# A change to a kernel

A Trainium2 kernel in Tile. Each change is traced through the code before it is run; then its result is given, and at the end why.

## The inputs

From the reference program:

~~~python
D_MODEL = 1024
BATCH = 1
SEQ = 512
DEPTH = 2
WINDOWS = (128, 512, 2048)
DILATIONS = (1, 4, 16)
N_GROUPS = 3
HEADS_PER_GROUP = 8
HEAD_DIM = 128
N_ATTN_HEADS = N_GROUPS * HEADS_PER_GROUP
ATTN_OUT_WIDTH = HEADS_PER_GROUP * HEAD_DIM
QKV_WIDTH = N_GROUPS * 3 * HEADS_PER_GROUP * HEAD_DIM
NUM_BUCKETS = 32
MAX_DISTANCE = 2048
LRU_WIDTH = D_MODEL
LRU_BLOCKS = 4
LRU_BLOCK_WIDTH = LRU_WIDTH // LRU_BLOCKS
LRU_CONV_WIDTH = 4
LRU_C = 8.0
D_FF = 3 * D_MODEL
FFN_CONV_WIDTH = 3
RMS_EPS = 1e-6
NEG_INF = -1e30
N_ATTN_LAYERS = (DEPTH + 1) // 2
N_LRU_LAYERS = DEPTH // 2
CHUNK = 64
Q_BLOCK = 128
N_MEM = 256
EPS = 1e-6
DA_HEADS = 4
DA_DIM = 64
DA_VDIM = 2 * DA_DIM
SB_HEADS = 4
SB_DIM = 64
MLA_HEADS = 4
MLA_NOPE = 64
MLA_ROPE = 32
MLA_V = 64
MLA_Q_RANK = 256
MLA_KV_RANK = 128
ROPE_THETA = 10000.0
MAX_DISTANCE_2 = 128
MEM_HEADS = 4
MEM_DIM = 64
D_FF_2 = 4 * D_MODEL
MIX_WIDTH = DA_HEADS * DA_VDIM + SB_HEADS * SB_DIM + MLA_HEADS * MLA_V
def setup_inputs(seed=0):
    out = dict(first_inputs(seed))
    for name, value in second_inputs(seed + 1).items():
        if name != "x":
            out[name + "_2"] = value
    return out
def setup_inputs(seed=0):
    import zlib
    import numpy as np
    out = dict(_drawn_inputs(seed))
    spreads = {}
    factors = {'lru_ga_b': 8.0,
     'lru_gx_b': 8.0,
     'rel_bias_2': 4.768,
     'mix_norm_g_2': 8.0,
     'da_q_norm_g_2': 8.0,
     'da_k_norm_g_2': 8.0,
     'da_lambda_2': 5.4,
     'da_subln_g_2': 8.0,
     'sb_out_g_2': 8.0,
     'mla_cq_norm_g_2': 8.0,
     'mla_ckv_norm_g_2': 8.0,
     'mla_q_norm_g_2': 8.0,
     'mla_k_norm_g_2': 8.0,
     'mla_out_g_2': 8.0,
     'memx_norm_g_2': 8.0,
     'mem_norm_g_2': 8.0,
     'mem_q_norm_g_2': 8.0,
     'mem_k_norm_g_2': 8.0,
     'ffn_norm_g_2': 6.582}
    for name, (base, spread) in spreads.items():
        noise = np.random.default_rng([zlib.crc32(name.encode()), seed]).standard_normal(out[name].shape)
        drawn = base * np.exp(spread * noise) if base else spread * noise
        out[name] = __import__('jax').numpy.asarray(drawn.astype(out[name].dtype))
    for name, factor in factors.items():
        out[name] = (out[name] * factor).astype(out[name].dtype)
    return out
~~~

## The kernel

This version passes the check below. Parts that the changes do not touch are left out, as marked.

~~~python
import math
from contextlib import ExitStack
import numpy as np
import concourse.bass as bass
import concourse.tile as tile
from concourse import mybir
from concourse.masks import make_identity
F32 = mybir.dt.float32
F32R = mybir.dt.float32r
I32 = mybir.dt.int32
AF = mybir.ActivationFunctionType
ALU = mybir.AluOpType
# ... lines 13 to 15 left out
S = 512
D = 1024
P = 128
NT = S // P
KD = D // P
NEG = -1e30
# ... lines 22 to 24 left out
def pipe(gens):
    live = []
    for g in gens:
        live.append(g)
        live = [x for x in live if next(x, 0) is None]
        yield
    while live:
        live = [x for x in live if next(x, 0) is None]
        yield
def chain(*gens):
    for g in gens:
        yield from g
def chain_list(*lists):
    return [g for l in lists for g in l]
def weave(*streams):
    live = list(streams)
    while live:
        live = [(g, n) for g, n in live if all([next(g, 0) is None for _ in range(n)])]
def halves(n, step):
    return [(i, min(n, i + step)) for i in range(0, n, step)]
class Net:
    def __init__(self, ctx, tc, a):
# ... lines 47 to 50 left out
        self.raws = pool("raws", 3)
        self.ws = pool("ws", 5)
        self.nrm = pool("nrm", 2)
# ... lines 54 to 56 left out
        self.ident = self.const.tile([P, P], F32, name="ident")
        make_identity(nc, self.ident)
        self.ones = self.const.tile([P, 1], F32, name="ones")
        nc.gpsimd.memset(self.ones, 1.0)
        self.x = self.const.tile([P, NT, D], F32, name="x")
        self.hT = self.const.tile([P, 2, KD, S], F32R, name="hT")
# ... lines 63 to 67 left out
        self.n = 0
        self.last_gelu = None
    def nm(self, s):
        self.n += 1
        return f"{s}_{self.n}"
    def bank(self):
# ... lines 74 to 92 stand in the diff
        mm(out, sh, ml, start=False, stop=False)
        mm(out, sl, mh, start=False, stop=last)
    def split_to(self, dst, src, hi=None):
        self.nc.scalar.copy(dst[:, 0], src)
        self.nc.vector.tensor_sub(dst[:, 1], src, dst[:, 0].bitcast(F32))
    def bcast_row(self, vec, n=D, tag="gb", pool=None):
        g = (pool or self.nrm).tile([P, n], F32, tag=tag, name=self.nm("gb"))
        self.nc.sync.dma_start(g, hbm(vec, 0, [[0, P], [1, n]]))
        return g
    def rsqrt(self, ss, scale, shape, tag):
        nc = self.nc
        t = self.tiny.tile([P, 4] + shape, F32, tag=tag, name=self.nm("rs"))
        v, y, nm, b = (t[:, i] for i in range(4))
        if shape[0] <= 1:
            nc.vector.tensor_scalar(v, ss, scale, EPS, op0=ALU.mult, op1=ALU.add)
            nc.gpsimd.tensor_tensor(y, v, self.mhalf[:, :shape[0]], op=ALU.pow)
        else:
            nc.scalar.activation(v, ss, AF.Ln, bias=self.eps, scale=scale)
            nc.vector.tensor_scalar(nm, ss, -0.5 * scale, -0.5 * EPS, op0=ALU.mult, op1=ALU.add)
# ... lines 112 to 114 left out
            nc.vector.scalar_tensor_tensor(y, b, 1.5, y, op0=ALU.add, op1=ALU.mult)
        return y
    def rms(self, src, n=D):
        nc = self.nc
        scr = self.nrm.tile([P, n], F32, tag="scr", name=self.nm("sq"), bufs=1)
        ss = self.tiny.tile([P, 1], F32, tag="ss", name=self.nm("ss"))
        nc.scalar.activation(scr, src, AF.Square, accum_out=ss)
        return self.rsqrt(ss, 1.0 / n, [1], "rs1")
    def to_T(self, src, dst, t):
        nc = self.nc
        for h in range(2):
            b = self.tbank()
            for j in range(4):
                k = 4 * h + j
                nc.tensor.transpose(b[:, j * P:(j + 1) * P], src[:, k * P:(k + 1) * P], self.ident)
            bv = b.rearrange("p (k c) -> p k c", k=4)
            self.split_to(dst[:, :, 4 * h:4 * h + 4, t * P:(t + 1) * P], bv)
    def prenorm(self, t, gb, dst=None, src=None):
        src = self.x[:, t] if src is None else src
        rstd = self.rms(src)
        xn = self.nrm.tile([P, D], F32, tag="xn", name=self.nm("xn"))
        self.nc.vector.scalar_tensor_tensor(xn, src, rstd, gb, op0=ALU.mult, op1=ALU.mult)
        yield
        yield
        self.to_T(xn, self.hT if dst is None else dst, t)
    def postnorm(self, y, t, gb):
        rstd = self.rms(y)
        self.nc.vector.scalar_tensor_tensor(y, y, rstd, gb, op0=ALU.mult, op1=ALU.mult)
        eng = self.nc.gpsimd if t < NT - 1 else self.nc.vector
        eng.tensor_add(self.x[:, t], self.x[:, t], y)
    def after(self, t):
        if self.next_g is None:
            self.nc.sync.dma_start(self.out[t * P:(t + 1) * P], self.x[:, t])
            return
        if self.next_gb is None:
            self.next_gb = self.bcast_row(self.next_g)
        yield from self.prenorm(t, self.next_gb)
    def up(self, out, w, cols=(0, S)):
        c0, c1 = cols
# ... lines 154 to 181 left out
    def toeplitz_view(self, scratch, L, h0, nh, c0, n):
        H = scratch.shape[1]
        return hbm(scratch, h0 * L + c0, [[H * L - 1, P], [L, nh], [1, n]])
    def attn(self, l):
        a, nc = self.a, self.nc
        Wq, Wo = a["attn_w_qkv"][0], a["attn_w_o"][0]
        SC = 128 ** -0.5
        hT = self.hT
        with ExitStack() as cx:
# ... lines 191 to 194 left out
            one = cx.enter_context(self.tc.tile_pool(name="at_c", bufs=1))
            sm = cx.enter_context(self.tc.tile_pool(name="at_s", bufs=2))
            scr = []
            LS = (383, 255, 255)
            def setup():
# ... lines 200 to 202 left out
                for g in range(3):
                    oh = self.nrm.tile([P, D], F32, tag="xn", name=self.nm("oh"))[:33, :LS[g]]
                    nc.sync.dma_start(oh, a[f"c_oh{g}"])
                    scr.append(self.dram.tile([P, 8, LS[g]], F32, name=f"tz{g}"))
                    self.toeplitz(lambda h, g=g: tb[:, g * 8 + h:g * 8 + h + 1], oh, LS[g], 8, scr[g],
                                  lambda: self.nrm.tile([P, D], F32, tag="scr", name=self.nm("fz"), bufs=1))
# ... lines 209 to 211 left out
            def qk_evac(dst, b, g, scale):
                src = b if g == 0 else b.rearrange("p (u r) -> p r u", r=4)
# ... lines 214 to 218 left out
            def proj(hp, g):
                base = g * 3072 + hp * 256
# ... lines 221 to 224 left out
                if hp == 0 and g == 0:
                    ws = [self.w_in(Wq, c) for _, c, _ in jobs]
                    bs = [self.bank() for _ in jobs]
# ... lines 228 to 258 left out
            def bias(hp):
# ... lines 260 to 262 left out
            def scores(hp, g):
# ... lines 264 to 266 left out
                for i in range(2):
                    h = 2 * hp + i
                    if g == 0:
                        p = self.nrm.tile([P, D], F32, tag=("xn", "gb")[i], name=self.nm("p0"))
                        bs = [self.bank(), self.bank()]
                        spans = [(0, 0, 1, 0, P), (1, 0, 2, P, 256), (2, 1, 2, 384, 256), (3, 1, 2, 640, 256)]
                        stat = ST[hp][0][:, i]
                    else:
                        p = p12.tile([P, S], F32, tag="p12", name=self.nm("p"))
                        bs = [self.bank()]
# ... lines 277 to 279 left out
                    nm = sm.tile([P, 4], F32, tag="nm", name=self.nm("nm"), bufs=4)
                    for t, bi, nk, o, n in spans:
                        bo = o - 384 * bi
                        k0 = (t + 1 - nk) * P
# ... lines 284 to 385 left out
    def ffn1(self, l, fill=None):
        a, nc = self.a, self.nc
        W1, W2 = a["ffn_w_up"][l], a["ffn_w_down"][l]
        NF, CH = 24, 4
        with ExitStack() as cx:
            acts = cx.enter_context(self.tc.tile_pool(name=f"ff1_{l}", bufs=8))
            tmp = cx.enter_context(self.tc.tile_pool(name=f"ff1t_{l}", bufs=3))
            one = cx.enter_context(self.tc.tile_pool(name=f"ff1c_{l}", bufs=1))
# ... lines 394 to 397 left out
            A = {}
# ... lines 399 to 405 left out
            def up_evac(f, bg, bv):
# ... lines 407 to 410 left out
                A[f] = acts.tile([P, 2, S], F32R, tag="act", name=self.nm("act"))
                self.split_to(A[f], g)
            def ups(fs, split=False):
                if split:
                    ws = [(self.w_in(W1, f * P), self.w_in(W1, (NF + f) * P)) for f in fs]
                    bs = [(self.bank(), self.bank()) for f in fs]
# ... lines 417 to 429 left out
            def down(c, first, last):
                def tail(t, h, b):
                    ys = yacc[:, t, h * 512:(h + 1) * 512]
                    if first:
                        nc.scalar.copy(ys, b)
                    else:
                        nc.vector.tensor_add(ys, ys, b)
                ks = list(range(c * CH, c * CH + CH))
# ... lines 438 to 489 left out
    def lru(self, l):
        a, nc = self.a, self.nc
        Win, Wo = a["lru_w_in"][0], a["lru_w_out"][0]
        with ExitStack() as cx:
            acts = cx.enter_context(self.tc.tile_pool(name="lru_a", bufs=8))
            xcs = cx.enter_context(self.tc.tile_pool(name="lru_x", bufs=4))
            tmp = cx.enter_context(self.tc.tile_pool(name="lru_t", bufs=2))
            one = cx.enter_context(self.tc.tile_pool(name="lru_c", bufs=1))
# ... lines 498 to 516 left out
            def xb(js, split=False):
                if split:
                    ws = [self.w_in(Win, j * P) for j in js]
                    bs = [self.bank() for j in js]
# ... lines 521 to 530 left out
            def gates(n):
# ... lines 532 to 534 left out
                for d in range(2):
                    j = 2 * n + d
                    th = []
                    for i in range(2):
# ... lines 539 to 543 left out
                        nc.scalar.activation(th[i], b, AF.Tanh, bias=hb[:, i, j:j + 1], scale=0.5)
# ... lines 545 to 547 left out
                    nc.scalar.activation(t, th[0], AF.Tanh, bias=c2, scale=c2)
                    nc.scalar.activation(y, th[0], AF.Exp, bias=c4, scale=c4)
                    nc.vector.tensor_scalar(t, t, -1.0, 0.0, op0=ALU.mult, op1=ALU.max)
                    nc.scalar.activation(y, y, AF.Copy, bias=0.5, scale=0.5)
                    nc.scalar.activation(dd, t, AF.Copy, bias=1.0)
                    nc.vector.tensor_mul(e, dd, y)
                    nc.vector.scalar_tensor_tensor(y, e, -2.0, y, op0=ALU.add, op1=ALU.mult)
                    nc.vector.tensor_mul(e, t, y)
                    nc.scalar.activation(e, e, AF.Copy, bias=1.0, scale=2.0)
                    nc.scalar.activation(t, t, AF.Sqrt)
                    bb = th[1]
                    nc.vector.scalar_tensor_tensor(bb, bb, 1.0, XC[j], op0=ALU.add, op1=ALU.mult)
                    nc.vector.tensor_mul(t, t, y)
                    nc.vector.tensor_mul(bb, bb, t)
                    nc.vector.tensor_tensor_scan(HS[:, j], e, bb, 0.0, op0=ALU.mult, op1=ALU.add)
            A = {}
            def gb(j):
                b = self.bank()
                self.up(b, self.w_in(Win, D + j * P))
                g = tmp.tile([P, S], F32, tag="g", name=self.nm("g"), bufs=2)
                nc.scalar.activation(g, b, AF.Gelu_apprx_tanh)
                nc.vector.scalar_tensor_tensor(g, HS[:, j], -1.0, g, op0=ALU.mult, op1=ALU.mult)
                A[j] = acts.tile([P, 2, S], F32R, tag="act", name=self.nm("gh"))
                self.split_to(A[j], g)
# ... lines 572 to 578 left out
            gb(0)
            gates(3)
            for j in range(1, 8):
                gb(j)
            yt = one.tile([P, NT, D], F32, name="lru_y", tag="hsy")
            self.out_proj(Wo, A, lambda t: yt[:, t], gpost)
    def out_proj(self, W, A, yt, gpost, mid=None):
        nc = self.nc
        def tail(t, h, b, last):
            ys = yt(t)[:, h * 512:(h + 1) * 512]
            if not last:
                nc.scalar.copy(ys, b)
            else:
                nc.vector.tensor_add(ys, ys, b)
        self.down(W, range(4), A, lambda *k: tail(*k, False))
        if mid is not None:
            mid()
        self.down_last(W, range(4, 8), A, lambda *k: tail(*k, True), lambda t: self.postnorm(yt(t), t, gpost))
    def setup2(self, pool):
        a, nc = self.a, self.nc
        L = 639
        self.da_scr = self.dram.tile([P, 8, L], F32, name="da_scr")
        tb = pool.tile([32, 8], F32, name="tb2")
        nc.sync.dma_start(tb, a["rel_bias_2"])
        oh = self.nrm.tile([P, D], F32, tag="xn", name=self.nm("oh"))[:32, :L]
# ... lines 604 to 614 stand in the diff
        nc.sync.dma_start(self.rope, a["c_rope"].rearrange("(t p) c f -> p t c f", p=P))
    def lnexp_tables(self):
        with ExitStack() as cx:
            if self.last_gelu is not None:
                cx.enter_context(self.tc.issue_after(self.last_gelu.ins))
            self.nc.scalar.preload_act_table_set("natural_log_exp_and_others")
        self.lnexp = True
    def small_cols(self, l):
        a, nc = self.a, self.nc
        rows = self.nrm.tile([P, D], F32, tag="xn", name=self.nm("rows"))[:10, :P]
# ... lines 625 to 628 left out
        for r, (v, m) in enumerate(vec):
            nc.sync.dma_start(rows[r:r + 1].rearrange("o (m c) -> o m c", m=m), hbm(v, 0, [[1, 1], [0, m], [1, P // m]]))
        b = self.tbank()
        nc.tensor.transpose(b[:, :10], rows, self.ident[:10, :10])
# ... lines 633 to 639 left out
        self.gc, self.g2 = c, g
        lp = self.nrm.tile([P, D], F32, tag="xn", name=self.nm("lp"))
# ... lines 642 to 649 left out
        nc.vector.tensor_scalar(sm[:, 5:6], sm[:, 4:5], -self.lam_init, None, op0=ALU.add)
        self.neglam = sm[:, 5:6]
    def head_rstd(self, src, nh, dh, tag):
        nc = self.nc
        sq = self.nrm.tile([P, D], F32, tag="scr", name=self.nm("hsq"), bufs=1)[:, :nh * dh].rearrange("p (h d) -> p h d", h=nh)
        ss = self.tiny.tile([P, nh], F32, tag=f"hss{nh}", name=self.nm("hss"))
        nc.scalar.activation(sq, src, AF.Square)
        nc.vector.reduce_sum(ss, sq, axis=AX.X)
        return self.rsqrt(ss, 1.0 / dh, [nh], f"hrs{nh}")
    def proj_tok(self, W, c0, width, consume):
        nk = 2 if width > 256 else 4
        ws = []
        def tok(t):
            if not ws:
                ws.extend(self.w_rows(W, k, nk, c0, width) for k in range(0, KD, nk))
            b = self.bank()
            for k in range(KD):
                w = ws[k // nk]
                self.mm3(b[:, :width], self.hT[:, 0, k, t * P:(t + 1) * P], self.hT[:, 1, k, t * P:(t + 1) * P],
                         w[:, 0, k % nk], w[:, 1, k % nk], k == 0, k == KD - 1)
            yield
            yield from consume(t, b)
        return [tok(t) for t in range(NT)]
    def exp_rows(self, p, stat, w):
        nm = self.tiny.tile([P, 1], F32, tag="nmax", name=self.nm("nmax"), bufs=8)
        self.nc.vector.tensor_scalar(nm, stat[:, 0:1], -1.0, None, op0=ALU.mult)
        self.nc.scalar.activation(p, p, AF.Exp, bias=nm, accum_out=stat[:, 1:2])
# ... lines 677 to 684 left out
    def o_scaled(self, b, nh, dh, c, pool, tag, bufs):
        nc = self.nc
        sq = self.nrm.tile([P, D], F32, tag="scr", name=self.nm("osq"), bufs=1)[:, :nh * dh].rearrange("p (h d) -> p h d", h=nh)
        ss = self.tiny.tile([P, 4], F32, tag="oss", name=self.nm("oss"))
        bv = b[:, :nh * dh].rearrange("p (h d) -> p h d", h=nh)
        nc.scalar.activation(sq, bv, AF.Square)
        nc.vector.reduce_sum(ss, sq, axis=AX.X)
        if c is not None:
            nc.vector.tensor_mul(ss, ss, c)
            nc.vector.tensor_mul(ss, ss, c)
        f = self.rsqrt(ss, 1.0 / dh, [4], "ors")
        if c is not None:
            nc.vector.tensor_mul(f, f, c)
        on = pool.tile([P, nh * dh], F32, tag=tag, name=self.nm("on"), bufs=bufs)
        nc.vector.tensor_mul(on.rearrange("p (h d) -> p h d", h=nh), bv, f[:, :, None].to_broadcast([P, nh, dh]))
        return on
    def y_write(self, on, nb, gcol, kb, i):
        nc = self.nc
        b = self.tbank()
        for j in range(nb):
            nc.tensor.transpose(b[:, j * P:(j + 1) * P], on[:, j * P:(j + 1) * P], self.ident)
        bv = b[:, :nb * P].rearrange("p (k c) -> p k c", k=nb)
        hi = self.hT[:, 0, kb:kb + nb, i * P:(i + 1) * P]
        nc.scalar.activation(hi, bv, AF.Copy, scale=gcol)
        nc.vector.scalar_tensor_tensor(self.hT[:, 1, kb:kb + nb, i * P:(i + 1) * P], bv, gcol, hi.bitcast(F32),
                                       op0=ALU.mult, op1=ALU.subtract)
    def mem_kv(self, l):
        a, nc = self.a, self.nc
        W = a["w_mem_kv_2"][l]
        gb = self.bcast_row(a["mem_norm_g_2"][l])
        mT = []
        def norm(t):
            m = self.raws.tile([P, D], F32, tag="raw", name=self.nm("mem"))
            nc.sync.dma_start(m, a["mem_2"][0, t * P:(t + 1) * P])
            mt = self.ws.tile([P, 2, KD, P], F32R, tag="w", name=self.nm("mT"))
            mT.append(mt)
            yield from self.prenorm(0, gb, dst=mt, src=m)
        yield from pipe(norm(t) for t in range(2))
        bs = [self.bank(), self.bank()]
        for k in range(0, KD, 2):
            w = self.w_rows(W, k, 2, 0)
            for t in range(2):
                for kk in range(2):
                    self.mm3(bs[t], mT[t][:, 0, k + kk], mT[t][:, 1, k + kk], w[:, 0, kk], w[:, 1, kk],
                             k + kk == 0, k + kk == KD - 1)
            yield
        for t in range(2):
            b = bs[t]
            kv = b[:, :256].rearrange("p (h d) -> p h d", h=4)
            r = self.head_rstd(kv, 4, 64, "m")
            kn = self.nrm.tile([P, D], F32, tag="xn", name=self.nm("kn"))[:, :256]
# ... lines 736 to 739 left out
            for j in range(2):
                nc.tensor.transpose(b2[:, j * P:(j + 1) * P], kn[:, j * P:(j + 1) * P], self.ident)
            nc.vector.tensor_copy(self.kTm[:, :, t * P:(t + 1) * P], b2[:, :256].rearrange("p (j c) -> p j c", j=2))
    def mix(self, l):
        a, nc = self.a, self.nc
        W, Wo = a["w_in_2"][l], a["w_out_2"][l]
        with ExitStack() as cx:
            one = cx.enter_context(self.tc.tile_pool(name=f"mx_c_{l}", bufs=1))
            b8 = cx.enter_context(self.tc.tile_pool(name=f"mx_b8_{l}", bufs=2))
            pTs = cx.enter_context(self.tc.tile_pool(name=f"mx_pt_{l}", bufs=3))
            ons = cx.enter_context(self.tc.tile_pool(name=f"mx_on_{l}", bufs=2))
            QS = one.tile([P, 2, 2, S], F32, name=self.nm("QS"), tag="QS")
            QZ = one.tile([P, 4, 2, S], F32, name=self.nm("QZ"), tag="b16")
            for q in (QZ, QS):
                nc.gpsimd.memset(q[64:128, :, 0], 0.0)
                nc.gpsimd.memset(q[0:64, :, 1], 0.0)
            gqk = one.tile([P, 2, 96], F32, name=self.nm("gqk"))
            weave((self.mem_kv(l), 1))
            self.small_cols(l)
            xd = self.dram.tile([S, D], F32, name=self.nm("xd"))
            for t in range(NT):
                nc.sync.dma_start(xd[t * P:(t + 1) * P], self.x[:, t])
            nc.sync.dma_start(gqk[:, 0], hbm(a["mla_q_norm_g_2"][l], 0, [[0, P], [1, 96]]))
            nc.sync.dma_start(gqk[:, 1], hbm(a["mla_k_norm_g_2"][l], 0, [[0, P], [1, 96]]))
# ... lines 764 to 773 stand in the diff
                qn = self.nrm.tile([P, D], F32, tag="xn", name=self.nm("qn"))[:, :512]
                nc.vector.tensor_mul(qn.rearrange("p (h d) -> p h d", d=64), bv, r[:, :, None].to_broadcast([P, 8, 64]))
                yield
                b2 = self.tbank()
                for h in range(4):
                    nc.tensor.transpose(b2[:, h * P:(h + 1) * P], qn[:, h * P:(h + 1) * P], self.ident)
                bt = b2.rearrange("p (h c) -> p h c", h=4)
                c = slice(t * P, (t + 1) * P)
                if q:
                    nc.scalar.activation(QZ[0:64, :, 0, c], bt[0:64], AF.Copy, scale=g2[0:64, 0:1])
                    nc.vector.tensor_scalar(QZ[64:128, :, 1, c], bt[64:128], g2[64:128, 0:1], None, op0=ALU.mult)
                else:
                    nc.scalar.copy(kT[:, :, c], bt)
            def v_evac(t, b):
                nc.scalar.copy(V[:, t], b)
                yield
            def sv_evac(t, b):
                nc.scalar.copy(VS[:, t], b[:, :256])
                nc.vector.tensor_copy(CQ[:, t], b[:, 256:])
                yield
            def ck_evac(t, b):
                nc.scalar.copy(CK[:, t], b[:, 32:192])
                yield
            def sb_proj(j):
                b = self.bank()
                self.up(b, self.w_in(W, 1536 + j * P))
                yield
                if j < 2:
                    nc.scalar.activation(QS[0:64, j, 0], b[0:64], AF.Copy, scale=0.125)
                    nc.vector.tensor_scalar(QS[64:128, j, 1], b[64:128], 0.125, None, op0=ALU.mult)
                else:
                    nc.scalar.copy(KS[:, j - 2], b)
# ... lines 806 to 809 left out
                for k in range(i + 1):
                    nc.tensor.matmul(o[:, oc:oc + dv], pT[:, k * P:(k + 1) * P], v(k), start=(k == 0), stop=(k == i))
            def da(i, h):
                w = (i + 1) * P
                if h == 0:
# ... lines 815 to 828 stand in the diff
                yield
                r = self.tiny.tile([P, 1], F32, tag="dar", name=self.nm("dar"))
                nc.vector.reciprocal(r, sc[:, h, 1, 1:2])
                nc.vector.scalar_tensor_tensor(r, r, sc[:, h, 0, 1:2], self.neglam, op0=ALU.mult, op1=ALU.mult)
                nc.vector.scalar_tensor_tensor(p[:, 0, :w], p[:, 1, :w], r, p[:, 0, :w], op0=ALU.mult, op1=ALU.add)
                yield from pv(o, h * P, p[:, 0], i, lambda k: V[:, k, h * P:(h + 1) * P], P)
                if h == 3:
                    yield
# ... lines 837 to 846 stand in the diff
                    O["s", i] = self.bank()
# ... lines 848 to 873 stand in the diff
                sq = self.nrm.tile([P, D], F32, tag="scr", name=self.nm("csq"), bufs=1)
                nc.scalar.activation(sq[:, :256], CQ[:, t], AF.Square, accum_out=ss[:, 0:1])
                nc.scalar.activation(sq[:, :128], CK[:, t, :128], AF.Square, accum_out=ss[:, 1:2])
                nc.scalar.activation(sq[:, :32], CK[:, t, 128:], AF.Square, accum_out=ss[:, 2:3])
                nc.vector.tensor_scalar(ss[:, 0:1], ss[:, 0:1], 0.5, None, op0=ALU.mult)
                r = self.rsqrt(ss[:, 0:2], 1.0 / 128, [2], "crs")
                nc.vector.tensor_scalar(xn[:, :256], CQ[:, t], r[:, 0:1], None, op0=ALU.mult)
                nc.vector.tensor_scalar(xn[:, 256:384], CK[:, t, :128], r[:, 1:2], None, op0=ALU.mult)
                yield
                b2 = self.tbank()
                cT = self.nrm.tile([P, 2, 4, P], F32R, tag="gb", name=self.nm("cT"))
                for j in range(3):
                    nc.tensor.transpose(b2[:, j * P:(j + 1) * P], xn[:, j * P:(j + 1) * P], self.ident)
                for j in range(3):
                    bj = b2[:, j * P:(j + 1) * P]
                    nc.scalar.activation(cT[:, 0, j], bj, AF.Copy, scale=gc[:, 5 + j:6 + j])
                    nc.vector.scalar_tensor_tensor(cT[:, 1, j], bj, gc[:, 5 + j:6 + j], cT[:, 0, j].bitcast(F32),
                                                   op0=ALU.mult, op1=ALU.subtract)
                yield
                bq, bk = self.bank(), self.bank()
                for k in range(2):
                    self.mm3(bq[:, :384], cT[:, 0, k], cT[:, 1, k], wq[:, 0, k], wq[:, 1, k], k == 0, k == 1)
                self.mm3(bk, cT[:, 0, 2], cT[:, 1, 2], wk[:, 0, 0], wk[:, 1, 0], True, True)
# ... lines 897 to 900 left out
                sq = self.nrm.tile([P, D], F32, tag="scr", name=self.nm("msq"), bufs=1)
# ... lines 902 to 907 left out
                nc.vector.tensor_scalar(s2[:, 4:8], s2[:, 4:8], ss[:, 2:3], None, op0=ALU.add)
                r2 = self.rsqrt(s2, 1.0 / 96, [8], "mrs")
                nc.vector.tensor_mul(MQ[:, t], bqv, r2[:, 0:4, None].to_broadcast([P, 4, 96]))
                nc.vector.tensor_mul(MK[:, t, :, :64], bkv[:, :, :64], r2[:, 4:8, None].to_broadcast([P, 4, 64]))
                nc.vector.tensor_mul(MK[:, t, :, 64:], CK[:, t, None, 128:].to_broadcast([P, 4, 32]),
                                     r2[:, 4:8, None].to_broadcast([P, 4, 32]))
                nc.scalar.copy(MV[:, t], bkv[:, :, 64:])
            MT = {}
            def mla_rope(i):
                x = (MQ, MK)[i]
                for t in range(NT):
                    nc.vector.tensor_mul(x[:, t], x[:, t], gqk[:, i, None].to_broadcast([P, 4, 96]))
                cs = [self.rope[:, :, None, j].to_broadcast([P, NT, 4, 16]) for j in range(2)]
                T = self.nrm.tile([P, D], F32, tag="xn", name=self.nm("rp")).rearrange(
                    "p (n t h f) -> p n t h f", n=4, t=NT, h=4)
                x1, x2 = x[:, :, :, 64:80], x[:, :, :, 80:96]
                v = nc.vector
                v.tensor_mul(T[:, 0], x1, cs[0])
                v.tensor_mul(T[:, 1], x2, cs[1])
                v.tensor_mul(T[:, 2], x2, cs[0])
# ... lines 928 to 934 stand in the diff
                    for t in range(NT):
                        nc.tensor.transpose(b[:96, t * P:(t + 1) * P], x[:, t, h], self.ident)
                    if i == 0:
                        nc.scalar.activation(MT[i][:96, h], b[:96], AF.Copy, scale=96 ** -0.5)
                    else:
                        nc.vector.tensor_copy(MT[i][:96, h], b[:96])
                    yield
            def mla(i, h):
                w = (i + 1) * P
                if h == 0:
                    O["m", i] = self.bank()
                    SC["m", i] = self.tiny.tile([P, 4, 2], F32, tag="mst", name=self.nm("mst"))
                o, sc = O["m", i], SC["m", i]
                b = self.bank()
                nc.tensor.matmul(b[:, :w], MT[0][:96, h, i * P:(i + 1) * P], MT[1][:96, h, :w], start=True, stop=True)
                p = self.nrm.tile([P, D], F32, tag=("gb", "xn")[h % 2], name=self.nm("mp"))
                nc.vector.tensor_tensor_reduce(out=p[:, :w], in0=b[:, :w], in1=self.cmask[:, 512 - w:],
                                               op0=ALU.add, op1=ALU.max, scale=1.0, scalar=-3e38,
                                               accum_out=sc[:, h, 0:1])
                self.exp_rows(p[:, :w], sc[:, h], w)
                yield
                yield from pv(o, h * 64, p, i, lambda k: MV[:, k, h], 64)
                if h == 3:
                    yield
                    c = self.tiny.tile([P, 4], F32, tag="mc", name=self.nm("mc"))
                    nc.vector.reciprocal(c, sc[:, :, 1])
# ... lines 961 to 1024 stand in the diff
        self.next_g, self.next_gb = self.gains[1], None
        QZ = [b_qz[:, i * 512:(i + 1) * 512].rearrange("p (j m c) -> p j m c", j=2, m=2) for i in range(2)]
        for q in QZ:
            nc.gpsimd.memset(q[64:128, :, 0], 0.0)
            nc.gpsimd.memset(q[0:64, :, 1], 0.0)
        oTs = [b_o[:, i * 512:(i + 1) * 512].rearrange("p (w j c) -> p w j c", w=2, j=2) for i in range(2)]
        wo = []
        def consume(t, b):
            if not wo:
                wo.extend(self.w_rows(Wo, 0, 2, h * 512) for h in range(2))
# ... lines 1035 to 1040 left out
            for j in range(2):
                nc.tensor.transpose(b2[:, j * P:(j + 1) * P], qn[:, j * P:(j + 1) * P], self.ident)
            bt = b2[:, :256].rearrange("p (j c) -> p j c", j=2)
            qz = QZ[t % 2]
            nc.scalar.activation(qz[0:64, :, 0], bt[0:64], AF.Copy, scale=self.g2[0:64, 1:2])
            nc.vector.tensor_scalar(qz[64:128, :, 1], bt[64:128], self.g2[64:128, 1:2], None, op0=ALU.mult)
# ... lines 1047 to 1049 left out
            bs = [self.bank(), self.bank()]
            for h in range(4):
                nc.tensor.matmul(bs[h // 2][:, (h % 2) * 256:(h % 2) * 256 + 256], qz[:, h // 2, h % 2],
                                 self.kTm[:, h // 2], start=True, stop=True)
            for j in range(2):
                nc.vector.reduce_max(sc[:, 0, 2 * j:2 * j + 2], bs[j].rearrange("p (h k) -> p h k", h=2), axis=AX.X)
            nc.vector.tensor_scalar(sc[:, 0], sc[:, 0], -1.0, None, op0=ALU.mult)
            for h in range(4):
                nc.scalar.activation(p[:, h], bs[h // 2][:, (h % 2) * 256:(h % 2) * 256 + 256], AF.Exp,
                                     bias=sc[:, 0, h:h + 1], accum_out=sc[:, 1, h:h + 1])
            yield
            o = self.bank()
            for j in range(2):
                b3 = self.tbank()
                for i in range(4):
                    nc.tensor.transpose(b3[:, i * P:(i + 1) * P],
                                        p[:, 2 * j + i // 2, (i % 2) * P:(i % 2 + 1) * P], self.ident)
# ... lines 1067 to 1076 left out
            on = b_n[:, 256:512]
            nc.vector.tensor_mul(on.rearrange("p (h d) -> p h d", h=4), o[:, :256].rearrange("p (h d) -> p h d", h=4),
# ... lines 1079 to 1081 left out
            for j in range(2):
                nc.tensor.transpose(b4[:, j * P:(j + 1) * P], on[:, j * P:(j + 1) * P], self.ident)
# ... lines 1084 to 1094 left out
    def ffn2(self, l):
        a, nc = self.a, self.nc
        W1, W2 = a["w_ff1_2"][l], a["w_ff2_2"][l]
        NF, CH = 32, 4
        with self.tc.tile_pool(name=f"ff2_{l}", bufs=8) as acts, \
                self.tc.tile_pool(name=f"ff2t_{l}", bufs=3) as tmp, self.tc.tile_pool(name=f"ff2w_{l}", bufs=2) as ws2:
            A = {}
            def up_evac(f, b):
# ... lines 1103 to 1105 left out
                A[f] = acts.tile([P, 2, S], F32R, tag="act", name=self.nm("act"))
                self.split_to(A[f], r)
            def ups(fs, split=False):
                if split:
                    ws = [self.w_in(W1, f * P) for f in fs]
                    bs = [self.bank() for f in fs]
# ... lines 1112 to 1122 left out
            def down(c, first, last):
                def tail(t, h, b):
                    xs = self.x[:, t, h * 512:(h + 1) * 512]
                    nc.vector.tensor_add(xs, xs, b)
                ks = list(range(c * CH, c * CH + CH))
# ... lines 1128 to 1139 left out
    def down_gen(self, W, ks, A, tail):
        for h in range(2):
            bs = [self.bank() for t in range(NT)]
            for i, k in enumerate(ks):
                if i % 2 == 0:
                    w = self.w_rows(W, k, 2, h * 512)
                for t in range(NT):
                    self.mm3(bs[t], A[k][:, 0, t * P:(t + 1) * P], A[k][:, 1, t * P:(t + 1) * P],
                             w[:, 0, i % 2], w[:, 1, i % 2], i == 0, i == len(ks) - 1)
                yield
            for t in range(NT):
                tail(t, h, bs[t])
    def down(self, W, ks, A, tail):
        weave((self.down_gen(W, ks, A, tail), 1))
    def down_last(self, W, ks, A, tail, post=None, pool=None):
        ws = [[self.w_rows(W, k, 2, h * 512, pool=pool if h else None) for k in ks[::2]] for h in range(2)]
        def tok(t):
            bs = []
# ... lines 1158 to 1170 left out
        weave((pipe(tok(t) for t in range(NT)), 1))
# ... lines 1172 to 1177 left out
        net.next_g, net.next_gb = a[gains[stages[0]]][layer[stages[0]]], None
        for t in range(NT):
            tc.nc.sync.dma_start(net.x[:, t], a["x"][0, t * P:(t + 1) * P])
        weave((pipe(net.after(t) for t in range(NT)), 1))
# ... lines 1182 to 1244 left out
_OUTS = [((1, S, D), 'float32')]
def kernel(**inputs):
# ... lines 1247 to 1255 left out
    shape, dtype = _OUTS[0]
# ... lines 1257 to 1261 left out
~~~

## The check

Each version is built for the chip and then run in the instruction-level simulator with its race detector on. The run must end, and the outputs must be finite and agree with the reference within bounds. A version can fail by a data race, a semaphore race, a deadlock, NaN or inf, wrong values, a read of memory that it has not written, or a refusal by the build. The simulator fills memory that was never written with NaN and refuses most reads of bytes that still belong to an earlier tile. Tile gives a tile its slot at its first write; tiles of one tag take their slots in the order in which the code first writes them, while other ready work may be reordered; a deadlock over slots is found when the kernel is built.

## Change 1, to the kernel above

~~~diff
--- before.py
+++ after.py
@@ -74,19 +74,19 @@
         return self.ps.tile([P, 512], F32, tag="acc", name=self.nm("acc"), bufs=6)
     def tbank(self):
         return self.ps.tile([P, 512], F32, tag="tr", name=self.nm("tr"), bufs=2)
-    def weight(self, src, shape, pool=None):
+    def weight(self, src, shape, pool=None, tag="w"):
         nc = self.nc
         a, b = shape
         raw = self.raws.tile([P, a, b], F32, tag="raw", name=self.nm("raw"), padded_shape=[P, 1024 // b, b])
         nc.sync.dma_start(raw, src)
-        w = (pool or self.ws).tile([P, 2, a, b], F32R, tag="w", name=self.nm("w"), padded_shape=[P, 2, 1024 // b, b])
+        w = (pool or self.ws).tile([P, 2, a, b], F32R, tag=tag, name=self.nm("w"), padded_shape=[P, 2, 1024 // b, b])
         nc.scalar.copy(w[:, 0], raw)
         nc.vector.tensor_sub(w[:, 1], raw, w[:, 0].bitcast(F32))
         return w
     def w_in(self, W, c0, width=P):
         return self.weight(W[:, c0:c0 + width].rearrange("(k p) c -> p k c", p=P), (W.shape[0] // P, width))
-    def w_rows(self, W, k0, nk, c0, width=512, pool=None):
-        return self.weight(W[k0 * P:(k0 + nk) * P, c0:c0 + width].rearrange("(k p) c -> p k c", p=P), (nk, width), pool)
+    def w_rows(self, W, k0, nk, c0, width=512, **k):
+        return self.weight(W[k0 * P:(k0 + nk) * P, c0:c0 + width].rearrange("(k p) c -> p k c", p=P), (nk, width), **k)
     def mm3(self, out, sh, sl, mh, ml, first, last):
         mm = self.nc.tensor.matmul
         mm(out, sh, mh, start=first, stop=False)
@@ -604,11 +604,11 @@
         nc.sync.dma_start(oh, a["c_ohda"])
         self.toeplitz(lambda h: tb[:, h:h + 1], oh, L, 8, self.da_scr,
                       lambda: self.nrm.tile([P, D], F32, tag="scr", name=self.nm("fz"), bufs=1))
-        self.smask = pool.tile([P, 512], F32, name="smask")
+        self.smask = pool.tile([P, P], F32, name="smask")
         self.cmask = pool.tile([P, 512], F32, name="cmask")
         nc.gpsimd.memset(self.smask, 0.0)
         nc.gpsimd.memset(self.cmask, 0.0)
-        nc.gpsimd.affine_select(out=self.smask[:, 384:], in_=self.smask[:, 384:], pattern=[[-1, P]], base=-1,
+        nc.gpsimd.affine_select(out=self.smask, in_=self.smask, pattern=[[-1, P]], base=-1,
                                 channel_multiplier=1, compare_op=ALU.is_ge, fill=NEG)
         nc.gpsimd.memset(self.cmask[0:64, 448:], NEG)
         self.rope = pool.tile([P, NT, 2, 16], F32, name="rope")
@@ -764,10 +764,15 @@
             gc, g2 = self.gc, self.g2
             kT = b8.tile([P, 4, S], F32, tag="b8", name=self.nm("kT"))
             V = b8.tile([P, NT, 512], F32, tag="b8", name=self.nm("V"))
-            KS = one.tile([P, 2, S], F32, name=self.nm("KS"), tag="KS")
-            VS = one.tile([P, NT, 256], F32, name=self.nm("VS"), tag="VS")
+            KV = one.tile([P, 2048], F32, name=self.nm("KV"), tag="KV")
+            KS = KV[:, :1024].rearrange("p (j c) -> p j c", j=2)
+            VS = KV[:, 1024:].rearrange("p (t c) -> p t c", t=NT)
             CQ = one.tile([P, NT, 256], F32, name=self.nm("CQ"), tag="CQ")
             CK = one.tile([P, NT, 160], F32, name=self.nm("CK"), tag="CK")
+            MV = CQ.rearrange("p t (h d) -> p t h d", h=4)
+            xf = self.x.rearrange("p t d -> p (t d)")
+            MQ = xf[:, :1536].rearrange("p (t h d) -> p t h d", t=NT, h=4)
+            MK = xf[:, 1536:3072].rearrange("p (t h d) -> p t h d", t=NT, h=4)
             def da_norm(t, b, q):
                 bv = b.rearrange("p (h d) -> p h d", d=64)
                 r = self.head_rstd(bv, 8, 64, "d")
@@ -815,14 +820,13 @@
                     O["d", i] = self.bank()
                     SC["d", i] = self.tiny.tile([P, 4, 2, 2], F32, tag="dast", name=self.nm("dast"))
                 o, sc = O["d", i], SC["d", i]
-                bias = self.nrm.tile([P, D], F32, tag="gb", name=self.nm("bd")).rearrange("p (m k) -> p m k", m=2)
-                nc.sync.dma_start(bias[:, :, 512 - w:], self.toeplitz_view(self.da_scr, 639, 2 * h, 2, 127 + 512 - w, w))
-                nc.gpsimd.memset(bias[0:64, :, 448:], NEG)
-                p = self.x[:, (4 * i + h) % NT].rearrange("p (m k) -> p m k", m=2)
+                p = self.nrm.tile([P, D], F32, tag=("xn", "gb")[h % 2], name=self.nm("bd")).rearrange("p (m k) -> p m k", m=2)
+                nc.sync.dma_start(p[:, :, :w], self.toeplitz_view(self.da_scr, 639, 2 * h, 2, 127 + 512 - w, w))
+                nc.gpsimd.memset(p[0:64, :, w - 64:w], NEG)
                 for m in range(2):
                     b = self.bank()
                     nc.tensor.matmul(b[:, :w], QZ[:, h, m, i * P:(i + 1) * P], kT[:, h, :w], start=True, stop=True)
-                    nc.vector.tensor_tensor_reduce(out=p[:, m, :w], in0=b[:, :w], in1=bias[:, m, 512 - w:],
+                    nc.vector.tensor_tensor_reduce(out=p[:, m, :w], in0=b[:, :w], in1=p[:, m, :w],
                                                    op0=ALU.add, op1=ALU.max, scale=1.0, scalar=-3e38,
                                                    accum_out=sc[:, h, m, 0:1])
                     self.exp_rows(p[:, m, :w], sc[:, h, m], w)
@@ -837,10 +841,10 @@
                     c = self.tiny.tile([P, 4], F32, tag="dac", name=self.nm("dac"))
                     nc.vector.reciprocal(c, sc[:, :, 0, 1])
                     on = self.o_scaled(o, 4, P, c, ons, "onda", 3)
-                    writes.append(lambda: self.y_write(on, 4, g2[:, 2:3], 0, i))
-                    if done:
-                        yield
-                        flush()
+                    yield
+                    self.y_write(on, 4, g2[:, 2:3], 0, i)
+                    yield
+                    yield from out_last(i)
             def sb(i, h):
                 w = (i + 1) * P
                 if h == 0:
@@ -848,26 +852,26 @@
                 o = O["s", i]
                 j, m = divmod(h, 2)
                 b = self.bank()
-                nc.tensor.matmul(b[:, :w], QS[:, j, m, i * P:(i + 1) * P], KS[:, j, :w], start=True, stop=True)
+                nc.tensor.matmul(b[:, :w], QS[:, j, m, i * P:(i + 1) * P], KS[:, j, :w], start=True, stop=False,
+                                 skip_group_check=True)
                 z = self.nrm.tile([P, D], F32, tag=("xn", "gb")[h % 2], name=self.nm("z")).rearrange("p (m k) -> p m k", m=2)
                 zm, e = z[:, 0, :w], z[:, 1, :w]
-                nc.vector.tensor_add(zm, b[:, :w], self.smask[:, 512 - w:])
-                nc.scalar.activation(e, zm, AF.Abs)
+                nc.tensor.matmul(b[:, w - P:w], self.ident, self.smask, start=False, stop=True, skip_group_check=True)
+                nc.scalar.activation(e, b[:, :w], AF.Abs)
                 nc.scalar.activation(e, e, AF.Exp, scale=-1.0)
                 nc.scalar.activation(e, e, AF.Ln, bias=1.0)
                 yield
-                nc.vector.scalar_tensor_tensor(e, zm, 0.0, e, op0=ALU.max, op1=ALU.add)
+                nc.vector.scalar_tensor_tensor(e, b[:, :w], 0.0, e, op0=ALU.max, op1=ALU.add)
                 rev = e[:, ::-1]
                 nc.vector.tensor_tensor_scan(rev, self.ones.to_broadcast([P, w]), rev, 0.0, op0=ALU.mult, op1=ALU.add)
-                nc.vector.tensor_sub(zm, zm, e)
+                nc.vector.tensor_sub(zm, b[:, :w], e)
                 nc.scalar.activation(zm, zm, AF.Exp)
                 yield
                 yield from pv(o, h * 64, zm, i, lambda k: VS[:, k, h * 64:(h + 1) * 64], 64)
                 if h == 3:
                     yield
-                    on = self.o_scaled(o, 4, 64, None, ons, "onsb", 2)
-                    yield
-                    self.y_write(on, 2, gc[:, 3:4], 4, i)
+                    on = self.o_scaled(o, 4, 64, None, ons, "onsb", 4)
+                    writes.append(lambda: self.y_write(on, 2, gc[:, 3:4], 4, i))
             def mla_up(t):
                 xn = self.nrm.tile([P, D], F32, tag="xn", name=self.nm("cn"))
                 ss = self.tiny.tile([P, 3], F32, tag="css", name=self.nm("css"))
@@ -928,7 +932,7 @@
                 v.tensor_mul(T[:, 3], x1, cs[1])
                 v.tensor_sub(x1, T[:, 0], T[:, 1])
                 v.tensor_add(x2, T[:, 2], T[:, 3])
-                MT[i] = b8.tile([P, 4, S], F32, tag="b8", name=self.nm("mT"))
+                MT[i] = one.tile([P, 4, S], F32, tag=("QS", "KV")[i], name=self.nm("mT"))
                 yield
                 for h in range(4):
                     b = self.tbank()
@@ -961,64 +965,62 @@
                     on = self.o_scaled(o, 4, 64, c, ons, "onml", 2)
                     yield
                     self.y_write(on, 2, gc[:, 4:5], 6, i)
-                    yield
-                    yield from out_last(i)
+                    done.append(i)
             done, writes = [], []
             def flush():
-                while writes:
-                    writes.pop(0)()
-            def finish():
-                done.append(1)
-                flush()
-                yield
+                for f in writes:
+                    f()
+                    yield
             units = [(i, h) for i in range(NT) for h in range(4)]
+            back = [(i, h) for i in (3, 2, 1, 0) for h in range(4)]
+            weave((pipe(chain_list(self.proj_tok(W, 2048, 512, sv_evac), self.proj_tok(W, 2528, 192, ck_evac))), 1))
+            wq = self.weight(a["w_mla_uq_2"][l].rearrange("(k p) c -> p k c", p=P), (2, 384))
+            wk = self.weight(a["w_mla_ukv_2"][l].rearrange("(k p) c -> p k c", p=P), (1, 512))
+            weave((pipe(sb_proj(j) for j in range(4)), 1), (pipe(mla_up(t) for t in range(NT)), 1))
             weave((pipe(chain_list(self.proj_tok(W, 0, 512, lambda t, b: da_norm(t, b, True)),
-                                   self.proj_tok(W, 512, 512, lambda t, b: da_norm(t, b, False)))), 1))
-            weave((pipe(da(i, h) for i, h in units), 1),
-                  (chain(pipe(chain_list(self.proj_tok(W, 1024, 512, v_evac), [sb_proj(j) for j in range(4)],
-                                         self.proj_tok(W, 2048, 512, sv_evac),
-                                         self.proj_tok(W, 2528, 192, ck_evac))), finish()), 2))
+                                   self.proj_tok(W, 512, 512, lambda t, b: da_norm(t, b, False)),
+                                   self.proj_tok(W, 1024, 512, v_evac))), 1),
+                  (chain(pipe(sb(i, h) for i, h in units), mla_rope(0), mla_rope(1)), 2))
             for t in range(NT):
                 nc.sync.dma_start(self.x[:, t], xd[t * P:(t + 1) * P])
-            M3 = one.tile([P, 4 * S * 2], F32, name=self.nm("M3"), tag="b16")
-            MQ = M3[:, :1536].rearrange("p (t h d) -> p t h d", t=NT, h=4)
-            MK = M3[:, 1536:3072].rearrange("p (t h d) -> p t h d", t=NT, h=4)
-            MV = M3[:, 3072:].rearrange("p (t h d) -> p t h d", t=NT, h=4)
-            wq = self.weight(a["w_mla_uq_2"][l].rearrange("(k p) c -> p k c", p=P), (2, 384))
-            wk = self.weight(a["w_mla_ukv_2"][l].rearrange("(k p) c -> p k c", p=P), (1, 512))
             A = {k: self.hT[:, :, k] for k in range(KD)}
             def tail(t, h, b):
                 xs = self.x[:, t, h * 512:(h + 1) * 512]
                 nc.vector.tensor_add(xs, xs, b)
-            weave((pipe(sb(i, h) for i, h in units), 1),
-                  (chain(pipe(mla_up(t) for t in range(NT)), mla_rope(0), mla_rope(1),
-                         self.down_gen(Wo, range(0, 4), A, tail)), 1))
-            wl, part = [], []
+            def part(ks, t, h, ws):
+                b = self.bank()
+                for i, k in enumerate(ks):
+                    w = ws[i // 2]
+                    self.mm3(b, A[k][:, 0, t * P:(t + 1) * P], A[k][:, 1, t * P:(t + 1) * P],
+                             w[:, 0, i % 2], w[:, 1, i % 2], i == 0, i == len(ks) - 1)
+                return b
+            def out_mid():
+                for h in range(2):
+                    ws = [self.w_rows(Wo, k, 2, h * 512) for k in (4, 6)]
+                    while len(done) < NT:
+                        yield
+                    for t in (3, 2, 1, 0):
+                        b = part(range(4, 8), t, h, ws)
+                        yield
+                        tail(t, h, b)
+                wl.extend([self.w_rows(Wo, k, 2, 0) for k in (0, 2)])
+                for i, tag in enumerate(("QS", "KV")):
+                    wl.append(self.w_rows(Wo, 2 * i, 2, 512, pool=one, tag=tag))
+                self.next_gb = self.bcast_row(self.next_g, tag="CQ", pool=one)
+            wl = []
             def out_last(t):
-                assert part
-                if not wl:
-                    wl.extend(self.w_rows(Wo, 6, 2, h * 512) for h in range(2))
-                bs = []
-                for h in range(2):
-                    b = self.bank()
-                    bs.append(b)
-                    for i in range(2):
-                        k = 6 + i
-                        self.mm3(b, A[k][:, 0, t * P:(t + 1) * P], A[k][:, 1, t * P:(t + 1) * P],
-                                 wl[h][:, 0, i], wl[h][:, 1, i], i == 0, i == 1)
+                assert wl
+                bs = [part(range(4), t, h, wl[2 * h:2 * h + 2]) for h in range(2)]
                 yield
                 for h in range(2):
                     tail(t, h, bs[h])
                 yield from self.after(t)
-                ready.append(t)
-            def mark():
-                part.append(1)
-                yield
-            ready = []
+            weave((chain(flush(), pipe(chain_list([mla(i, h) for i, h in units], [da(i, h) for i, h in back]))), 1),
+                  (out_mid(), 2))
             al = lambda t, n, dt=F32: one.tile([P, n], dt, tag=t, name=self.nm("al"))
-            weave((pipe(mla(i, h) for i, h in units), 1),
-                  (chain(self.down_gen(Wo, range(4, 6), A, tail), mark()), 1))
-            self.memory(l, al("QS", 2048), al("KS", 1024), al("VS", 1024, F32R), al("CQ", 1024), al("CK", 640))
+            b16 = al("b16", 4096)
+            b8s = [b8.tile([P, 2048], d, tag="b8", name=self.nm("al")) for d in (F32, F32R)]
+            self.memory(l, b8s[0], b16[:, :1024], b8s[1], b16[:, 1024:2048], b16[:, 2048:3072])
     def memory(self, l, b_p, b_qz, b_o, b_t, b_n):
         a, nc = self.a, self.nc
         W, Wo = a["w_mem_q_2"][l], a["w_mem_o_2"][l]
~~~

### Trace

1. The hunks, in diff order.
 - `weight`/`w_rows`: a `tag` argument; `pool` now goes by keyword.
 - `setup2`: `smask` shrinks to [P, 128].
 - `mix` tiles: KS and VS become halves of `KV` (2048 floats); MV views CQ; MQ and MK view `self.x`.
 - `da`: bias and probabilities share one `nrm` tile; `y_write` and `out_last(i)` follow directly.
 - `sb`: the mask is added by a second matmul; bank `b` is read across a yield; `onsb` has 4 bufs; its write is deferred.
 - `mla_rope`: MT goes to tags QS and KV.
 - Schedule: sb and MLA preparation first, then `mla`, then `da` backwards beside `out_mid`; new `wl`, `next_gb` and `memory` buffers.

2. Do callers survive `w_rows(..., **k)`? The printed calls are `self.w_rows(W, k, 2, h * 512, pool=pool if h else None)` and calls with at most five positionals, the fifth being `width`. `pool=None` falls back to `self.ws`. Closed.

3. Is the mask the same? The old window `smask[:, 512 - w:]` was zero except its last 128 columns. Now `nc.tensor.matmul(b[:, w - P:w], self.ident, self.smask, start=False, ...)` adds identᵀ·smask on those same columns. For w=128 the span is 0..128; for w=384, 256..384; for w=512, 384..512. The first matmul has `start=True` over `[:w]`, so every one of these columns has its bit set, and the Trainium skill's PSUM page says a matmul without the first flag adds there. Products are 0·(-1e30) and 1·(-1e30): finite. Then Abs gives 1e30, Exp gives 0, Ln(1) gives 0, max(b,0) gives 0, and exp(b−e) gives 0, as before.

4. Operands of `sb`: `scalar_tensor_tensor(e, b[:, :w], 0.0, e...)` and `tensor_sub(zm, b[:, :w], e)` each have one PSUM input, which the PSUM page permits. `zm` is written by the subtraction before its Exp. `e` is written by Abs first. Both matmul operands are F32. These are legal.

5. PSUM slots in the sb weave, 6 "acc" banks. Unit u takes `b` at step u and last reads it at u+1, older units running first, so about one score bank is live, plus at most two `O["s",i]` and one or two projection banks. That is at most 5. Separate live tiles never share a bank, so no collision arises between them.

6. Tag `xn` has 2 bufs, with z at even h and `qn` from `da_norm`. A z is written at sb step u and handed to `pv` at u+2; unit u is advanced before u+2 writes its own. A `qn` is written at one projection step and transposed at the next, before the next token writes another. So one of each is held. `pv`'s first lines are left out; its call follows the second yield. No cycle shows.

7. Does MV over CQ destroy input? `mla_up(t)` reads `CQ[:, t]` for Square and for `xn[:, :256]`, then ends with `nc.scalar.copy(MV[:, t], ...)`. MV[:, t] is 4·64=256 floats, exactly CQ[:, t]. Token t=3 touches only its own row. Tile orders the write after the reads.

8. MQ and MK over x: 4·4·96=1536 floats each, ending at 3072 of 4096. x is sent to `xd` earlier. The last MQ/MK readers are the transposes of `mla_rope`, emitted before `dma_start(self.x[:, t], xd[...])`. The saved x returns afterwards, and the tails add to it. Tile orders both DMAs against the views.

9. MT tags: `("QS", "KV")[i]`, 4·512=2048 floats, equal to QS (2·2·512) and KV (2048). Readers of QS, KS and VS are sb units, all exhausted in the chain before `mla_rope(0)`. Only `[:96]` is written and only `[:96]` is read.

10. hT lifetime. The sb writes to k 4,5 are kept in `writes` until `flush()`, after the DA projections, the last hT readers as input. Each lambda binds its own generator's `on` and `i`; 4 deferred tiles meet 4 `onsb` bufs. mla writes k 6,7 and da k 0..3. `out_mid` reads k 4..7 only after `len(done)` is 4.

11. Is `assert wl` met? Let `mla(3,3)` start at round r and `pv` yield m times. Done is appended at r+m+3. `da(3,3)` starts at r+4 and passes one yield, m, then three more, so `out_last(3)` starts at r+m+8. `out_mid` gets two steps per round from r+m+3 to r+m+7: 10 steps. It needs parts at steps 1..4 for h=0 and 5..8 for h=1; at step 9 the last tail runs and `wl` and `next_gb` are set. Nine of ten: the assertion holds by one step. Both units have i=3, so m agrees.

12. Slots behind `out_mid`: "w" takes 2+2+2 tiles on 5 bufs; the sixth reuses a tile whose matmuls were emitted at steps 1..4. `wl[2]` and `wl[3]` take QS and KV, 2·2·512=2048 floats, after all mla matmuls are emitted. `next_gb` takes CQ (1024 floats) after all MV reads. `wl[2*h:2*h+2]` gives k 0..3 for columns of h: correct weights.

13. `out_last(3)` then lets `after(3)` overwrite hT column block 3. Its readers, `part` for t=3 with k 4..7 and 0..3, are emitted earlier. `da(2)` writes block 2 only. The prenorm `xn` is live at about r+m+9..r+m+11 beside one da tile at a time, fitting two slots.

14. In-place da: the DMA fills `p[:, :, :w]`, the memset covers `[w-64:w]`, equal to the old 448.. shifted by 512−w. `tensor_tensor_reduce` reads `in1=p[:, m, :w]` and writes the same elements in place, one PSUM input. For w=128, columns 64..128 on partitions 0..63 are masked. No unwritten column is read.

15. `memory` gets b8 tiles of 2048 (kT and V are dead by then), and b16 thirds of 1024; the old widths were 2048, 1024, 1024, 1024, 640. `b_n[:, 256:512]` fits. Space: `onsb` adds 2 KiB and `smask` gives back 1.5 KiB, a 512-byte growth; the total cannot be formed because pools are left out.

16. Weighing: no fault was met. The riskiest new access is `wl` inside `out_last`, closed by the two-to-one weave rate in step 11; next is the shared CQ, closed by `copy(MV[:, t], ...)` coming last. Left-out `pv` lines and the small space growth are the remaining doubt. The forecast is a pass.

Verdict before the run: it passes the check (chance of passing: 84 in 100).

### Result

The version passed the check.

## Why change 1 passed

A near version deadlocked:

~~~text
DeadlockException: Deadlock detected!
Tile al_2184_14807 (needed by I-14810, InstMemset from kernel.py::1032) is waiting for a slot of tag 'b16' of pool 'mx_c_0' (bufs=1); all of that tag's slots are held by QZ_1546_11769.
Tile gb_2062_14310 (needed by I-14311, InstDMACopy from kernel.py::100) is waiting for a slot of tag 'CQ' of pool 'mx_c_0' (bufs=1); all of that tag's slots are held by CQ_1597_11993.
Tile w_1642_12390 (needed by I-12391, InstTensorCopy from kernel.py::83) is waiting for a slot of tag 'w' of pool 'ws' (bufs=5); all of that tag's slots are held by w_1632_12365, w_1634_12370, w_1636_12375, w_1638_12380, w_1640_12385.
[cut]
~~~

From that version to this one:

~~~diff
--- before.py
+++ after.py
@@ -974,14 +974,12 @@
             units = [(i, h) for i in range(NT) for h in range(4)]
             back = [(i, h) for i in (3, 2, 1, 0) for h in range(4)]
-            self.tc.print_pool_usage_by_space('SB') if False else None
-            weave((pipe(chain_list(self.proj_tok(W, 2048, 512, sv_evac), self.proj_tok(W, 2528, 192, ck_evac),
-                                   [sb_proj(j) for j in range(4)])), 1))
+            weave((pipe(chain_list(self.proj_tok(W, 2048, 512, sv_evac), self.proj_tok(W, 2528, 192, ck_evac))), 1))
             wq = self.weight(a["w_mla_uq_2"][l].rearrange("(k p) c -> p k c", p=P), (2, 384))
             wk = self.weight(a["w_mla_ukv_2"][l].rearrange("(k p) c -> p k c", p=P), (1, 512))
+            weave((pipe(sb_proj(j) for j in range(4)), 1), (pipe(mla_up(t) for t in range(NT)), 1))
             weave((pipe(chain_list(self.proj_tok(W, 0, 512, lambda t, b: da_norm(t, b, True)),
                                    self.proj_tok(W, 512, 512, lambda t, b: da_norm(t, b, False)),
                                    self.proj_tok(W, 1024, 512, v_evac))), 1),
-                  (chain(pipe(sb(i, h) for i, h in units), pipe(mla_up(t) for t in range(NT)),
-                         mla_rope(0), mla_rope(1)), 3))
+                  (chain(pipe(sb(i, h) for i, h in units), mla_rope(0), mla_rope(1)), 2))
             for t in range(NT):
                 nc.sync.dma_start(self.x[:, t], xd[t * P:(t + 1) * P])
~~~

The easiest place to break is tag `"w"` of `ws`, with 5 bufs. `wq` and `wk` stay there until the last `mla_up` token has used them, and a 512-wide `proj_tok` needs `nk = 2`, so 4 weight tiles held together: tok(0) uses all four, and each is kept until tok(3). Together that is 6 tiles for 5 slots.

In the passing version `weave((pipe(sb_proj(j) for j in range(4)), 1), (pipe(mla_up(t) for t in range(NT)), 1))` exhausts `mla_up` before those projections begin. There each `sb_proj` weight is used by its own `up` alone, so only one at a time is needed beside `wq` and `wk`.

The near version put `mla_up` behind all the `sb` units, beside the projections. Its message fits: `w_1642_12390` waits while w_1632 to w_1640 fill the tag. `nm` counts two names per weight, so six names running are `wq`, `wk` and the first projection's four, the fourth waiting (counting `nm` on from `CQ_1597` through the first weave of the near version names `wq` w_1632). `mla_up` cannot free `wq`: its `xn` tile follows the projections' `qn` tiles in tag order, and these need the fourth weight. The waits on `b16` and `CQ` come later in the code and follow from this. The rule comes from the task's slot order and the message.

On a chip. No chip run of this version is shown, and a pass in the simulator leaves that open.

The trace in hindsight. The outcome was forecast, but no step tested the place that broke the near version: 6 weights against 5 slots of `"w"` while `wq` and `wk` are held. Step 12 counts that tag only for `out_mid`; step 6 counts only `xn`. The verdict was decided by step 11, whose 9 of 10 steps recounts correctly.

Step 15 is false in "b16 thirds of 1024": `al("b16", 4096)` gives quarters, three of them used.

Steps 6 and 13 rested on the left-out lines of `pv`; step 11 needed only an equal m for equal i. The pass settles, for the build and simulator, the space total, the `wl` assertion and the `xn` slots.

To carry over. When weights from a shared rotating tag are held across a weave, count them together with every weight that the other stream needs at once, and where they are more than the tag's slots, check that the holder's last use does not itself follow that stream in another tag's order.
